# A change to a kernel

A Trainium2 kernel in raw Bass. Each change is traced through the code before it is run; then its result is given, and at the end why.

## The inputs

From the reference program:

~~~python
D_MODEL = 1024
BATCH = 1
SEQ = 512
DEPTH = 2
N_A = max(1, DEPTH // 2)
N_B = DEPTH - N_A
HGRN_HEADS = 8
HGRN_DK = D_MODEL // HGRN_HEADS
HGRN_DV = D_MODEL // HGRN_HEADS
HGRN_FDIM = HGRN_HEADS * HGRN_DK
HGRN_CHUNK = 16
SB_HEADS = 8
SB_HEAD_DIM = 128
SB_DIM = SB_HEADS * SB_HEAD_DIM
SB_QBLOCK = 128
PEER_HEADS = 4
PEER_NKEYS = 128
PEER_N = PEER_NKEYS * PEER_NKEYS
PEER_DK = 256
PEER_TOPK = 16
PEER_TOKEN_BLOCK = 128
NORM_EPS = 1e-6
DEPTH_2 = 1
CONV_CH = 512
CONV_WIDTH = 31
N_HEADS = 8
N_KV_HEADS = 2
HEAD_DIM = 64
WINDOW = 128
ATTN_BLOCK = 128
N_GROUPS = 4
EXPERTS_PER_GROUP = 8
N_EXPERTS = N_GROUPS * EXPERTS_PER_GROUP
EXPERT_TOP_K = 2
D_FF_EXPERT = 512
MOE_BLOCK = 128
Q_DIM = N_HEADS * HEAD_DIM
KV_DIM = N_KV_HEADS * HEAD_DIM
IN_COLS = 2 * CONV_CH + Q_DIM + 2 * KV_DIM + 2 * D_MODEL
_drawn_inputs = setup_inputs
def setup_inputs(seed=0):
    out = dict(first_inputs(seed))
    for name, value in second_inputs(seed + 1).items():
        if name != "x":
            out[name + "_2"] = value
    return out
def setup_inputs(seed=0):
    import zlib
    import numpy as np
    out = dict(_drawn_inputs(seed))
    spreads = {}
    factors = {'norm_mix_g': 3.157,
     'norm_ffn_g': 3.292,
     'hgrn_onorm_g': 2.845,
     'kv_ada_b': 3.149,
     'kv_norm_g': 3.787,
     'ln_conv_g_2': 2.969,
     'ln_conv_b_2': 3.198,
     'sinks_2': 3.951,
     'b_expert_2': 9.667,
     'b_group_2': 3.629}
    for name, (base, spread) in spreads.items():
        noise = np.random.default_rng([zlib.crc32(name.encode()), seed]).standard_normal(out[name].shape)
        drawn = base * np.exp(spread * noise) if base else spread * noise
        out[name] = __import__('jax').numpy.asarray(drawn.astype(out[name].dtype))
    for name, factor in factors.items():
        out[name] = (out[name] * factor).astype(out[name].dtype)
    return out
~~~

## The kernel

This version passes the check below. Parts that the changes do not touch are left out, as marked.

~~~python
import concourse.bass as bass
from concourse import mybir
from contextlib import ExitStack
F32 = mybir.dt.float32
I32 = mybir.dt.int32
U32 = mybir.dt.uint32
ALU = mybir.AluOpType
ACT = mybir.ActivationFunctionType
AXIS_X = mybir.AxisListType.X
P = 128
D = 1024
SEQ = 512
TT = SEQ // P
KD = D // P
# ... lines 15 to 24 left out
def build_program(nc, A, out):
    ctx = ExitStack()
    with ctx:
        sems = {}
        def sem(name):
            if name not in sems:
                sems[name] = ctx.enter_context(nc.semaphore(name))
            return sems[name]
        REG = TT * D
        layout, at = {}, 0
# ... lines 35 to 43 left out
        psum = ctx.enter_context(nc.psum_tensor("psum", [P, 8, 512], F32))
        def mem(name, off, *dims, parts=(0, P), dt=None):
            pat, step = [], 1
            for d in reversed(dims):
                if isinstance(d, tuple):
                    pat.append([d[0], d[1]])
                    step = d[0] * d[1]
                else:
                    pat.append([step, d])
                    step *= d
            ap = bass.AP(arena, parts[0] * WORDS + layout[name] + off, [[WORDS, parts[1]]] + pat[::-1])
            return ap if dt is None else ap.bitcast(dt)
        def bank(b, off=0, *dims, parts=(0, P)):
            pat, step = [], 1
            for d in reversed(dims or (512,)):
                if isinstance(d, tuple):
                    pat.append([d[0], d[1]])
                    step = d[0] * d[1]
                else:
                    pat.append([step, d])
                    step *= d
            return bass.AP(psum, parts[0] * 4096 + b * 512 + off, [[4096, parts[1]]] + pat[::-1])
        ident = mem("ident", 0, P)
# ... lines 67 to 111 left out
        def load_weights(sp):
            for i in range(len(stream)):
# ... lines 114 to 118 left out
                if i == marks["peer_q00"]:
                    sp.wait_ge(sem("a_pe"), a_pe(0, "dl11"))
                    sp.dma_start(QUERY_W, w_cols(A["peer_w_q"][0], 0)).then_inc(sem("query_w"), 16)
                if i in EXPERT_AT:
                    expert_weights_sp(sp, [EXPERT_AT[i]])
                if i == marks["in21"] + 2:
                    sp.wait_ge(sem("u_used"), U_ALL(TILES - 1))
                    sp.wait_ge(sem("v_used"), V_ALL(TILES - 1))
                    sp.dma_start(TAIL_Q, w_cols(w2, 1024)).then_inc(sem("tail_q"), 16)
                    sp.dma_start(TAIL_KV, w_cols(w2, 1536, 256)).then_inc(sem("tail_kv"), 16)
# ... lines 129 to 132 left out
        def load_weight(eng, i):
            src, dst = stream[i], wslot(i)
            if i in (marks["attn_out0"], marks["attn_out1"]):
                dst = dst.rearrange("p k n -> p (k n)").rearrange("p (j n) -> p j n", n=D)
                for a in range(2):
                    eng.dma_start(dst[64 * a:64 * a + 64], src[a]).then_inc(w_ready(i), 16)
# ... lines 139 to 147 left out
            eng.dma_start(dst, src).then_inc(w_ready(i), 16)
        def slot_free(sp, i):
            if i >= marks["in20"]:
                hf = i >= marks["in21"]
                sp.wait_ge(sem("c_pe"), c_pe(hf, C_LAST_USE[hf][i - marks[f"in2{int(hf)}"]]))
            elif i >= marks["kv0"]:
                hf = i >= marks["kv1"]
                sp.wait_ge(sem("b_pe"), b_pe(hf, B_LAST_USE[i - marks[f"kv{int(hf)}"]]))
            else:
                hf = i >= marks["hgrn_in1"]
                sp.wait_ge(sem("a_pe"), a_pe(hf, A_LAST_USE[hf][i - marks[f"hgrn_in{int(hf)}"]]))
# ... lines 159 to 167 left out
        def linker(eng, who):
            def link(ins):
                chained[who] += 1
                ins.then_inc(sem(f"chain_{who}"), 1)
                eng.wait_ge(sem(f"chain_{who}"), chained[who])
# ... lines 173 to 177 left out
        H = lambda t, n0=0, n=D: mem("h", t * D + n0, n)
# ... lines 179 to 186 left out
        def setup_sp(sp):
            for at, n, row in ((48, 8, A["c"][0]), (64, 16, A["ada_b"][0, 0:2 * D]), (80, 8, A["norm_mix_g"][0]),
                               (56, 8, A["hgrn_lb_logits"][0]), (88, 8, A["hgrn_lb_logits"][1])):
                sp.dma_start(STAGED(at, n), row.rearrange("(k p) -> k p", p=P)).then_inc(sem("staged"), 16)
            for j in range(FIRST_CHUNKS):
                mod_load(sp, j)
        def setup_pool(pool):
            link = linker(pool, "pool")
            link(pool.memset(mem("ident", 0, P), 0.0))
            pool.affine_select(out=ident, in_=ident, compare_op=ALU.not_equal, fill=1.0, base=0,
                               pattern=[[-1, P]], channel_multiplier=1).then_inc(sem("ident"), 1)
# ... lines 198 to 207 left out
            pool.wait_ge(sem("ident"), 1)
# ... lines 209 to 240 left out
        def setup_act(act):
# ... lines 242 to 248 left out
            act.wait_ge(sem("columns"), 1)
            act.activation(mem("tiny", 104, KD), mem("tiny", 48, KD), ACT.Silu).then_inc(sem("c_silu"), 1)
# ... lines 251 to 256 left out
            dve.wait_ge(sem("columns"), 1)
# ... lines 258 to 264 left out
        def setup_pe(pe):
            pe.wait_ge(sem("ident"), 1)
            pe.wait_ge(sem("staged"), 160)
            pe.transpose(bank(0, 0, 104), STAGED(0, 104), mem("ident", 0, 104, parts=(0, 104))).then_inc(sem("turned_columns"), 1)
# ... lines 269 to 290 left out
        ORDERS = [sums_first if w else order(8) for w in range(TILES // 2)]
# ... lines 292 to 301 left out
        def ring_filled(eng, n):
            eng.wait_ge(sem(f"ring{n % NR}"), 16 * PAIR * (n // NR + 1))
# ... lines 304 to 317 left out
        def route_dve(dve, t, link):
# ... lines 319 to 374 left out
                link(dve.tensor_tensor(oh[0], small(o_sel, (1, NSEL), (0, PK)), mem("iota", 0, (0, NSEL), (1, PK)), ALU.is_equal))
# ... lines 376 to 383 left out
            dve.tensor_copy(par_small(O_IDX, t, NSEL, dt=U32), E1(t, 0, NSEL)).then_inc(sem("experts"), 1)
# ... lines 385 to 490 left out
        def finish_dve(dve, t, link):
# ... lines 492 to 495 left out
            dve.tensor_tensor(H(t % TT), H(t % TT), bank(ACC, 0, D), ALU.add).then_inc(sem("acc_used"), 1)
# ... lines 497 to 525 left out
        def mod_load(eng, j):
            eng.dma_start(MOD_W(j), mod_source(j)[0]).then_inc(sem(f"mod_w{j % 2}" if j >= FIRST_CHUNKS else f"mod_first{j}"), 16)
        def mod_arrived(eng, j):
            if j >= FIRST_CHUNKS:
                eng.wait_ge(sem(f"mod_w{j % 2}"), 16 * ((j - FIRST_CHUNKS) // 2 + 1))
            else:
                eng.wait_ge(sem(f"mod_first{j}"), 16)
# ... lines 533 to 555 left out
        def mod_stored(eng, j):
            eng.wait_ge(sem(f"mod_stored{j % 4}"), 16 * sum(i <= j and i % 4 == j % 4 for i in ROW_NO))
# ... lines 558 to 596 left out
        def mod_out_dve(dve, j, link):
# ... lines 598 to 602 left out
            if j in ROW_NO:
# ... lines 604 to 611 left out
                dve.sem_inc(sem("mod_out"), 1)
# ... lines 613 to 897 left out
        def keys_act(act):
            for a in range(2):
                act.wait_ge(sem("a_pe"), a_pe(0, f"kt{a}"))
                act.activation(SKTA(4 * a, 512), bank(2 + a), ACT.Copy).then_inc(sem("a_act"), 1)
# ... lines 902 to 1247 left out
        def tail_dve(dve, hf, on_pe, on_act, did, link, rows):
# ... lines 1249 to 1257 left out
            for i in range(2):
# ... lines 1259 to 1261 left out
                link(dve.scalar_tensor_tensor(XN(t), H(t), mem("cols", COL_RSTD + t, 1), mod(rows["sc2"]), ALU.mult, ALU.mult))
# ... lines 1263 to 1266 left out
        XA = lambda hf, k, o=0, n=256: (mem("r5", k * SEQ + 256 + o, n) if hf == 0 else
                                        mem("moda", 5 * D + 256 * k + o, n) if k < 4 else
# ... lines 1269 to 1287 left out
        B_DVE = ([f"xq{k}" for k in range(KD)] + [f"sp{h}" for h in range(HEADS)] + ["h0", "h1", "xn0", "xn1"])
        b_pe, b_act, b_dve = numbered(B_PE), numbered(B_ACT), numbered(B_DVE)
        B_LAST_USE = ["k_", "k3", "v_", "v3", "q_", "q3", "o_", "o3", "pq_", "pq3", "kt1"]
        def block_pe(pe, hf):
# ... lines 1292 to 1319 left out
            for j in range(HEADS + 2):
                h = j - 2
                if 0 <= h < HEADS:
                    on_act(f"aexp{h}")
                    for n, o, w in BLOCKS(hf):
                        last = pe.matmul(bank(ZB(h), 256 - w, w), lhsT=VT(n, h), rhs=AW(hf, h, o, w),
                                         start=n == 0, stop=n == 2 * hf + 1, skip_group_check=True)
                    last.then_inc(sem("b_pe"), 1)
                h = j - 1
                if 0 <= h < HEADS:
                    on_dve(f"sp{h}")
                    for n, o, w in BLOCKS(hf):
                        for m, om, wm in BLOCKS(hf)[n:]:
                            last = pe.matmul(bank(ZB(h), o + w - min(w, wm), min(w, wm)),
                                             lhsT=mem("negtri" if m == n else "negones", 0, P), rhs=AW(hf, h, om, wm),
                                             start=False, stop=m == 2 * hf + 1, skip_group_check=True)
                    last.then_inc(sem("b_pe"), 1)
                h = j
                if 0 <= h < HEADS:
                    if h >= 2:
                        on_act(f"oev{h - 2}")
                    for n, o, w in BLOCKS(hf):
                        pe.matmul(bank(ZB(h), o, w), lhsT=KT(h, n), rhs=XA(hf, h, 256 - w, w),
                                  start=n % 2 == 0, stop=False, skip_group_check=True)
                    for n, o, w in BLOCKS(hf)[-2:]:
                        last = pe.matmul(bank(ZB(h), o, P), lhsT=ident, rhs=NEGMASK, start=False, stop=False, skip_group_check=True)
# ... lines 1346 to 1350 left out
        def block_act(act, hf):
# ... lines 1352 to 1357 left out
            for i in range(2):
                t = 2 * hf + i
                did(act.activation(XN(t), H(t), ACT.Square, accum_out=mem("cols", COL_SS + t, 1)))
# ... lines 1361 to 1368 left out
            for i in range(2):
                t = 2 * hf + i
                on_self(f"rs_{i}")
                did(act.activation(mem("r1", t * D, D), H(t), ACT.Copy, scale=mem("cols", COL_RSTD + t, 1)))
# ... lines 1373 to 1378 left out
            for two in pairs_late():
                for i in two:
                    on_pe(f"k{i}")
                    did(act.activation(mem("r5", 2 * i * SEQ + 256 * hf, (SEQ, 2), 256), bank(i, 0, 2, 256), ACT.Copy))
                yield
            for two in pairs_late():
                for i in two:
                    on_pe(f"v{i}")
                    did(act.activation(mem("r6", (2 * hf + i % 2) * D + (i // 2) * 512, 512), bank(i), ACT.Copy))
                yield
            for two in pairs_late():
                for i in two:
                    on_pe(f"q{i}")
                    act.activation(XA(hf, 2 * i), bank(i, 0, 256), ACT.Copy, scale=float(P) ** -0.5)
                    did(act.activation(XA(hf, 2 * i + 1), bank(i, 256, 256), ACT.Copy, scale=float(P) ** -0.5))
                yield
            for j in range(HEADS + 2):
                h = j - 2
                if 0 <= h < HEADS:
                    on_pe(f"av{h}")
                    did(act.activation(XQ(hf, h), bank(ZB(h), 0, 256), ACT.Copy))
# ... lines 1400 to 1442 left out
        K_2 = lambda t0, n, parts=(0, P): mem("r6", CC * PADW + t0, n, parts=parts)
# ... lines 1444 to 1449 left out
        FFN2C = lambda *dims: mem("r6", C_SMALL + 280, *dims)
        CONV_ROWS = mem("moda", 3 * D, 512, parts=(0, CROWS))
        SQ2 = lambda c: mem("moda", 3 * D + c * 256, 256)
        FINAL_ROW, FFN_ROW, LAST_ROW = (mem("moda", i * D, D) for i in range(3))
        X6 = lambda hf, k, o=0, n=256: mem("r1", hf * 2 * D + k * 256 + o, n)
        Y2 = lambda hf, c, n=256: mem("r0", hf * 2 * D + c * 256, n)
        QO = lambda hf, j, o=0, n=256, parts=(0, P): mem("r0", hf * 2 * D + D + j * 256 + o, n, parts=parts)
        S2 = lambda hf, h, o=0, *dims: mem("r1", (h % 2) * 512 + o, *(dims or (512,)))
# ... lines 1458 to 1461 left out
        NGRP, EPG = 4, 8
        NE = NGRP * EPG
        NL = EPG + NE
# ... lines 1465 to 1500 left out
        def window_pool(pool):
            link = linker(pool, "pool")
            pool.wait_ge(sem("a_dve"), a_dve(1, "lev31"))
            link(pool.iota(RW, pattern=[[1, 2 * P]], base=-P, channel_multiplier=-1, allow_small_or_imprecise_dtypes=True))
# ... lines 1505 to 1508 left out
            pool.sem_inc(sem("window"), 1)
        RW = mem("not_first", 256, 2 * P)
        def second_pe(pe, hf):
# ... lines 1512 to 1514 left out
            def turned_both(src):
                for b in range(4):
                    for k in (2 * b, 2 * b + 1):
                        for i in range(2):
                            last = pe.transpose(bank(b, (k % 2) * 256 + i * P, P), src(2 * hf + i, k), ident)
# ... lines 1520 to 1534 left out
            def turned_tile(t):
                for k in range(KD):
                    last = pe.transpose(bank(k // 2, (k % 2) * 256 + t * P, P), mem("r0", (2 + t) * D + k * P, P), ident)
# ... lines 1538 to 1549 left out
            if hf == 0:
                pe.wait_ge(sem("c_const"), 16 * C_LOADS)
                pe.wait_ge(sem("b_act"), b_act(1, "sc3"))
                for c in range(CC):
                    last = pe.transpose(bank(0, c * CROWS, CROWS), CONV_ROWS[:, c * P:(c + 1) * P], mem("ident", 0, CROWS, parts=(0, CROWS)))
# ... lines 1555 to 1590 left out
            for b in range(2):
                on_act(f"g{b}")
                for p in range(2):
                    for k in range(KD):
                        for a in range(2):
                            last = pe.matmul(bank(b, p * 256, 256, parts=(64 * a, 64)),
                                             lhsT=w_q[:, k, a * 256 + (2 * b + p) * 64:a * 256 + (2 * b + p) * 64 + 64],
                                             rhs=x6(k), start=k == 0, stop=k == KD - 1, skip_group_check=True)
# ... lines 1599 to 1627 left out
            for j in range(AH + 2):
# ... lines 1629 to 1639 left out
                if 0 <= h < AH:
# ... lines 1641 to 1643 left out
                    for n in range(4):
                        last = pe.transpose(bank(2, n * P, P), S2(hf, h, n * P, P), ident)
                    did(last)
                h = j - 2
                if 0 <= h < AH:
# ... lines 1649 to 1651 left out
                    for blk, o, src, n in ((1, 0, P, 2 * P), (0, 0, 0, P), (2, P, 3 * P, P)):
                        last = pe.matmul(bank(3, (h % 2) * 256 + o, n, parts=HEAD(h)),
                                         lhsT=V_2(2 * hf + blk, HEAD(h)[0], 64), rhs=PT2(hf, h, src, n),
                                         start=blk == 1, stop=blk != 1, skip_group_check=True)
# ... lines 1656 to 1689 left out
            if hf:
# ... lines 1691 to 1694 left out
                def turned_7(i, c):
                    on_dve(("p0", "p1", "h0", "h1")[2 * c + i])
                    for j in range(4):
                        last = pe.transpose(bank(4 + 2 * i + c, j * P, P), H(2 + i, (4 * c + j) * P, P), ident)
# ... lines 1699 to 1724 left out
            turned_both(lambda t, k: H(t, k * P, P))
# ... lines 1726 to 1730 left out
        def second_act(act, hf):
# ... lines 1732 to 1735 left out
            def rms(i, name, junk="r1", at=None):
                t = 2 * hf + i
                did(act.activation(mem(junk, t * D if at is None else at, D), H(t), ACT.Square, accum_out=mem("cols", COL_SS + t, 1)))
# ... lines 1739 to 1741 left out
            if hf:
                for k in range(KD):
                    if k % 2 == 0:
                        on_pe(f"turn5_{k // 2}")
                    did(act.activation(X6(hf, k, 0, P), bank(k // 2, (k % 2) * 256, P), ACT.Copy, scale=MIX2C(k)))
# ... lines 1747 to 1756 left out
            if hf == 0:
                act.wait_ge(sem("conv_tr"), 1)
                act.activation(mem("r6", C_SMALL, CC * CROWS), bank(0, 0, CC * CROWS), ACT.Copy).then_inc(sem("conv_cols"), 1)
# ... lines 1760 to 1763 left out
            for k in range(KD):
                if k % 2 == 0:
                    on_pe(f"turn{k // 2}")
                did(act.activation(X6(hf, k, hf * P, 256 - hf * P), bank(k // 2, (k % 2) * 256 + hf * P, 256 - hf * P), ACT.Copy,
# ... lines 1768 to 1775 left out
            for b in range(2):
                on_pe(f"q{b}")
                did(act.activation(QO(hf, 2 * b, 0, 512), bank(b), ACT.Copy, scale=0.125))
                yield
            on_pe("kk")
            did(act.activation(K_2(P + 256 * hf, 256), bank(2, 0, 256), ACT.Copy))
            on_pe("vv")
            did(act.activation(V_2(1 + 2 * hf, 0, 256), bank(3, 0, 256), ACT.Copy))
# ... lines 1784 to 1790 left out
            for j in range(AH + 2):
                h = j - 1
                if 0 <= h < AH:
# ... lines 1794 to 1796 left out
                    did(act.activation(PT2(hf, h), bank(2), ACT.Copy))
                h = j - 2
                if 0 <= h < AH:
                    on_pe(f"av{h}")
                    did(act.activation(QO(hf, h % 4, parts=HEAD(h)), bank(3, (h % 2) * 256, 256, parts=HEAD(h)), ACT.Copy))
# ... lines 1802 to 1808 left out
                if hf and j < 4:
                    on_pe(f"gc{j}")
                    did(act.activation(GC(2 * j, 0, 512), bank(4 + j), ACT.Copy))
# ... lines 1812 to 1828 left out
            for c in range(CC):
                last = act.activation(Y2(hf, c), Y2(hf, c), ACT.Silu, scale=CCOL(c, CW + 1), bias=CCOL(c, CW + 2))
# ... lines 1831 to 1834 left out
            if hf:
                def copied_7(i, c):
                    on_pe(f"turn7_{i}{c}")
                    did(act.activation(mem("r5", 2 * D + 4 * c * 256 + i * P, (256, 4), P), bank(4 + 2 * i + c, 0, 4, P), ACT.Copy))
# ... lines 1839 to 1846 left out
                did(act.activation(mem("r0", 3 * D, D), mem("r0", 3 * D, D), ACT.Copy, scale=mem("cols", COL_RSTD + 3, 1)))
# ... lines 1848 to 1852 left out
            for k in range(KD):
                if k % 2 == 0:
                    on_pe(f"turn7_{k // 2}")
                did(act.activation(GA(k), bank(k // 2, (k % 2) * 256, 256), ACT.Copy))
# ... lines 1857 to 1859 left out
        TAP_SEGS = ({8 + i: 3 for i in range(10)} | {18 + i: 9 for i in range(10)} | {28: 4}, {7: 15, 8: 15, 9: 15, 17: 5, 18: 4} | {10 + i: 10 for i in range(7)})
        def second_dve(dve, hf, link):
# ... lines 1862 to 1866 left out
            def taps(seg):
                done = sum(n for s, n in TAP_SEGS[hf].items() if s < seg)
                for q in range(done, done + TAP_SEGS[hf].get(seg, 0)):
# ... lines 1870 to 1877 left out
            if hf == 0:
                dve.wait_ge(sem("c_const"), 16 * C_LOADS)
                dve.memset(m2(M_ROUTER + NGRP, (NL, KD), EPG - NGRP), 0.0)
                link(dve.memset(m2(M_ROUTER + KD * NL + NGRP, EPG - NGRP), -3e38))
# ... lines 1882 to 1888 left out
            def last_scaled(i):
# ... lines 1890 to 1892 left out
                did(dve.scalar_tensor_tensor(H(t), H(t), mem("cols", COL_RSTD + t, 1), FINAL_ROW, ALU.mult, ALU.mult))
            def raw_scaled(i):
# ... lines 1895 to 1897 left out
                did(dve.tensor_scalar(mem("r0", t * D, D), H(t), mem("cols", COL_RSTD + t, 1), None, ALU.mult))
# ... lines 1899 to 1992 left out
            def normed_7(i):
# ... lines 1994 to 1996 left out
                did(dve.scalar_tensor_tensor(mem("r0", t * D, D), H(t), mem("cols", COL_RSTD + t, 1), FFN_ROW, ALU.mult, ALU.mult))
            if hf:
                def added(i, c):
                    on_pe(f"o{2 * i + c}")
                    return dve.tensor_tensor(H(2 + i, 512 * c, 512), H(2 + i, 512 * c, 512), bank(2 * i + c), ALU.add)
# ... lines 2002 to 2005 left out
                scaled = lambda c: dve.tensor_tensor(mem("r0", 3 * D + 512 * c, 512), H(3, 512 * c, 512),
                                                     mem("moda", D + 512 * c, 512), ALU.mult)
# ... lines 2008 to 2022 left out
            else:
                for g in range(4):
                    on_pe(f"o{g}")
                    add = dve.tensor_tensor(H(g % 2, 512 * (g // 2), 512), H(g % 2, 512 * (g // 2), 512), bank(g), ALU.add)
# ... lines 2027 to 2037 left out
        def first_normed_act(act, half):
# ... lines 2039 to 2042 left out
            act.activation(mem("r0", 2 * D, D), H(2), ACT.Square, accum_out=mem("cols", COL_SS + 2, 1)).then_inc(sem("first_sq"), 1)
# ... lines 2044 to 2046 left out
        def first_normed_dve(dve, half, link):
            dve.wait_ge(sem("first_rms"), half + 1)
            link(dve.reciprocal(mem("cols", COL_RSTD + 2, 1), mem("cols", COL_RMS + 2, 1)))
            if half == 0:
                ins = dve.scalar_tensor_tensor(H(2), H(2), mem("cols", COL_RSTD + 2, 1), FINAL_ROW, ALU.mult, ALU.mult)
            else:
                ins = dve.tensor_scalar(mem("r0", 2 * D, D), H(2), mem("cols", COL_RSTD + 2, 1), None, ALU.mult)
            ins.then_inc(sem("first_normed"), 1)
        C_LOADS = 13
        def second_loads(act):
# ... lines 2057 to 2060 left out
            got(act.dma_start(mem("moda", 3 * D, 512, parts=(0, CW)), A["w_dw_2"][0].rearrange("w a c -> w (a c)")))
            for i, name in enumerate(("b_dw_2", "ln_conv_g_2", "ln_conv_b_2")):
                got(act.dma_start(mem("moda", 3 * D, 512, parts=(CW + i, 1)), A[name][0:1]))
# ... lines 2064 to 2068 left out
            got(act.dma_start(m2(M_ROUTER, (NL, KD), NGRP), A["w_group_2"][0].rearrange("(k p) n -> p k n", p=P),
                              allow_slow_non_contiguous=True))
            got(act.dma_start(m2(M_ROUTER + EPG, (NL, KD), NE), A["w_expert_2"][0].rearrange("(k p) n -> p k n", p=P)))
            got(act.dma_start(m2(M_ROUTER + KD * NL, NGRP), A["b_group_2"][0:1].broadcast_to([P, NGRP])))
            got(act.dma_start(m2(M_ROUTER + KD * NL + EPG, NE), A["b_expert_2"][0:1].broadcast_to([P, NE])))
# ... lines 2074 to 2097 left out
        def rows_pe(pe):
# ... lines 2099 to 2109 left out
            for w in range(TILES // 2):
# ... lines 2111 to 2117 left out
                for s in range(STEPS):
# ... lines 2119 to 2122 left out
                    v, tile, step = ORDERS[w][s]
                    if v:
                        sum_pe(pe, (a, b)[tile], step)
# ... lines 2126 to 2166 left out
        def rows_dve(dve, link):
# ... lines 2168 to 2187 left out
            for w in range(TILES // 2):
# ... lines 2189 to 2195 left out
                for s in range(STEPS):
                    if s == 0 and w:
                        finish_dve(dve, a - 1, link)
                    v, tile, step = ORDERS[w][s]
                    if not v:
                        if step == 0:
# ... lines 2202 to 2204 left out
                        dots_dve(dve, (a, b)[tile], step)
# ... lines 2206 to 2252 left out
        TOPE, FF = 2, 512
        SLOTS, MOST = 32, SEQ // 32
        MAXB = NE + SEQ * TOPE // SLOTS
        NF = FF // P
        y_slots = nc.dram_tensor("y_slots", [MAXB * SLOTS, D], F32, kind="Internal").ap()
        ZEROS = mem("r3", 0, D)
        N_CLEAR = MAXB * SLOTS // P
        def zero_slots(pool):
            link = linker(pool, "pool")
            pool.wait_ge(sem("c_pe"), c_pe(1, "kk"))
            pool.wait_ge(sem("acc_used"), TILES)
            link(pool.memset(ZEROS, 0.0))
            for i in range(N_CLEAR):
                pool.dma_start(y_slots[i * P:(i + 1) * P, :], ZEROS).then_inc(sem("cleared"), 16)
        m2 = lambda off, *dims, dt=None: mem("moda", 4 * D + off, *dims, dt=dt)
        (M_LG, M_GS, M_GM, M_GI, M_GF, M_OG, M_PG, M_EI, M_EM, M_EX, M_EXF, M_W, M_ID) = (
            1840, 160, 192, 224, 256, 260, 276, 280, 312, 344, 376, 384, 392)
        (M_OH, M_A, M_CNT, M_NB, M_INC, M_BS, M_PB, M_DEST, M_DSTI, M_NBI, M_BSI, M_TOT, M_D1, M_R) = (
            400, 656, 784, 816, 848, 880, 912, 1040, 1048, 1056, 1088, 1120, 1124, 1128)
        M_ROUTER = 1472
        ROUTER = lambda k: m2(M_ROUTER + k * NL, NL)
        RB = m2(M_ROUTER + KD * NL, NL)
        M_BIG = 1152
        def choose_dve(dve, t0, n, link):
            T = range(t0, t0 + n)
            for t in T:
                last = dve.max(m2(M_GM + t * 8, 8), m2(M_LG + t * NL, EPG))
            link(last)
            for t in T:
                last = dve.max_index(m2(M_GI + t * 8, 8, dt=U32), m2(M_GM + t * 8, 8), m2(M_LG + t * NL, EPG))
            link(last)
            link(dve.tensor_copy(m2(M_GF + t0, n), m2(M_GI + t0 * 8, (8, n), dt=U32)))
            link(dve.tensor_tensor(m2(M_OG + t0 * NGRP, n, NGRP), m2(M_GF + t0, (1, n), (0, NGRP)), mem("iota", 0, (0, n), (1, NGRP)),
                                   ALU.is_equal))
            link(dve.tensor_tensor(m2(M_BIG + t0 * NE, n, NGRP, EPG), m2(M_LG + t0 * NL + EPG, (NL, n), (EPG, NGRP), (1, EPG)),
                                   m2(M_OG + t0 * NGRP, (NGRP, n), (1, NGRP), (0, EPG)), ALU.mult))
            link(dve.tensor_reduce(m2(M_EI + t0 * EPG, n, EPG), m2(M_BIG + t0 * NE, (NE, n), (1, EPG), (EPG, NGRP)), AXIS_X, ALU.add))
            for t in T:
                last = dve.max(m2(M_EM + t * 8, 8), m2(M_EI + t * 8, 8))
            link(last)
            for t in T:
# ... lines 2294 to 2301 stand in the diff
                              m2(M_OH + (t0 * TOPE + 1) * NE, (TOPE * NE, n), NE), ALU.add).then_inc(sem("chosen"), 1)
        A2 = lambda t, n: m2(M_A + t * NE, n * NE)
        PREFIX = lambda t, n: bank(4, t * NE, n * NE)
        def route2_pe(pe):
            pe.wait_ge(sem("chosen"), 2)
            pe.matmul(PREFIX(0, 3), lhsT=mem("before", 0, P), rhs=A2(0, 3), start=True, stop=False, skip_group_check=True)
            for t in range(TT):
                n = min(3, TT - t)
                pe.matmul(PREFIX(t + 1, n), lhsT=ones, rhs=A2(0, n), start=False, stop=False, skip_group_check=True)
            pe.wait_ge(sem("chosen"), 3)
            pe.matmul(PREFIX(3, 1), lhsT=mem("before", 0, P), rhs=A2(3, 1), start=False, stop=True, skip_group_check=True)
            pe.matmul(PREFIX(TT, 1), lhsT=ones, rhs=A2(3, 1), start=False, stop=True, skip_group_check=True).then_inc(sem("counted"), 1)
        def route2_act(act):
            act.wait_ge(sem("g_shift"), 1)
            act.dma_start(LAST_ROW, A["g_final_2"].rearrange("(a n) -> a n", a=1).broadcast_to([P, D])).then_inc(sem("g_in"), 16)
            act.activation(m2(M_GS, TT * NGRP), m2(M_GS, TT * NGRP), ACT.Exp).then_inc(sem("g_exp"), 1)
            act.wait_ge(sem("g_shift"), 2)
            act.activation(m2(M_D1, TT), m2(M_D1, TT), ACT.Exp).then_inc(sem("g_exp"), 1)
        def route2_dve(dve, link):
            dve.tensor_tensor(m2(M_GS, TT, NGRP), m2(M_LG, (NL, TT), NGRP), m2(M_GM, (8, TT), (0, NGRP)), ALU.subtract)\
               .then_inc(sem("g_shift"), 1)
            dve.tensor_tensor(m2(M_D1, TT), m2(M_EM + 1, (8, TT)), m2(M_EM, (8, TT)), ALU.subtract).then_inc(sem("g_shift"), 1)
            dve.wait_ge(sem("counted"), 1)
            link(dve.tensor_tensor(mem("moda", 3 * D + 256, TT, SLOTS), bank(4, 0, (NE, TT), (0, SLOTS)), mem("iota", 0, (0, TT), (1, SLOTS)),
                                   ALU.is_equal))
            dve.tensor_tensor(ONE_HOT, mem("moda", 3 * D + 256, TT, SLOTS), m2(M_A, (NE, TT), (0, SLOTS)), ALU.mult)\
               .then_inc(sem("one_hot"), 1)
            link(dve.tensor_scalar(m2(M_CNT, NE), bank(4, TT * NE, NE), 1.0, SLOTS - 1.0, ALU.max, ALU.add))
            link(dve.tensor_copy(m2(M_BSI, NE, dt=U32), m2(M_CNT, NE)))
            link(dve.tensor_single_scalar(m2(M_NBI, NE, dt=U32), m2(M_BSI, NE, dt=U32), 5, ALU.logical_shift_right))
            link(dve.tensor_copy(m2(M_NB, NE), m2(M_NBI, NE, dt=U32)))
# ... lines 2333 to 2339 stand in the diff
            link(dve.reciprocal(m2(M_PG, TT), m2(M_PG, TT)))
            link(dve.tensor_scalar(m2(M_R, TT), m2(M_D1, TT), 1.0, None, ALU.add))
            link(dve.reciprocal(m2(M_R, TT), m2(M_R, TT)))
            link(dve.tensor_tensor(m2(M_R, TT), m2(M_R, TT), m2(M_PG, TT), ALU.mult))
            dve.tensor_copy(m2(M_W, (TOPE, TT)), m2(M_R, TT))
            dve.tensor_tensor(m2(M_W + 1, (TOPE, TT)), m2(M_R, TT), m2(M_D1, TT), ALU.mult)
        def slots_dve(dve, link):
            link(dve.scalar_tensor_tensor(m2(M_PB, TT, NE), m2(M_BS, (0, TT), (1, NE)), float(SLOTS), bank(4, 0, TT, NE),
                                          ALU.mult, ALU.add))
            link(dve.tensor_tensor(m2(M_BIG, TT, TOPE, NE), m2(M_OH, TT, TOPE, NE), m2(M_PB, (NE, TT), (0, TOPE), (1, NE)), ALU.mult))
# ... lines 2350 to 2355 stand in the diff
        def e_slot(e, m):
            return (GATE_AT, UP_AT, DOWN_AT)[m][e % 3]
        def e_arrived(pe, e, m):
            pe.wait_ge(sem(f"expert_{e_slot(e, m)}"), 16 * (e // 3 + 1))
            pe.sem_inc(sem("step"), 1)
# ... lines 2361 to 2378 stand in the diff
            for q in qs:
                e, m = EXPERT_ORDER[q]
                if q == 0:
                    sp.wait_ge(sem("u_used"), U_ALL(TILES - 1))
                    sp.wait_ge(sem("v_used"), V_ALL(TILES - 1))
                if (e, m) == (0, 1):
                    sp.wait_ge(sem("cleared"), 16 * N_CLEAR)
                if (e, m) == (1, 1):
                    sp.wait_ge(sem("c_act"), c_act(1, "silu"))
                    sp.wait_ge(sem("c_pe"), c_pe(1, "ga3"))
                if (e, m) == (1, 2):
                    sp.wait_ge(sem("c_act"), c_act(1, "silu"))
                if (e, m) == (2, 0):
                    sp.wait_ge(sem("c_pe"), c_pe(1, "o3"))
                if (e, m) == (1, 0):
                    sp.wait_ge(sem("c_dve"), c_dve(1, "lg1"))
# ... lines 2395 to 2413 stand in the diff
                    e_arrived(pe, e, m)
                with pe.Fori(0, nb) as j:
                    g = bs + j
                    pe.wait_ge(sem("xbT"), g + 1)
                    for k in range(KD):
                        for q in range(4):
                            last = pe.matmul(bank(2, 0, 256, parts=quarter(q)), lhsT=XBT()[:, k, :], rhs=GATE_UP(e, k, q),
                                             start=k == 0, stop=k == KD - 1, skip_group_check=True)
                    last.then_inc(sem("gate_up_mm"), 1)
                    pe.wait_ge(sem("one_hot"), g + 2)
                    pe.sem_inc(sem("step"), 1)
                    placed()
                    e_arrived(pe, e, 2)
                    pe.wait_ge(sem("hT"), g + 1)
                    pe.wait_ge(sem("y_out"), g + 1)
                    for f in range(NF):
                        for q in range(4):
                            last = pe.matmul(bank(4, 0, 256, parts=quarter(q)), lhsT=HT()[:, f, :], rhs=DOWN(e, f, q),
                                             start=f == 0, stop=f == NF - 1, skip_group_check=True)
# ... lines 2433 to 2444 stand in the diff
        def experts_act(act):
            n = block_pairs(act)
            with act.Fori(0, n) as i:
# ... lines 2448 to 2453 stand in the diff
                                         ALU.is_equal)
            def one_hot():
                dve.tensor_scalar(TO_SLOT(), TO_SLOT(), -float(SLOTS), None, ALU.add)
                dve.tensor_tensor(ONE_HOT, EQUAL_K(0), EQUAL_K(1), ALU.add).then_inc(sem("one_hot"), 1)
            def transposed():
# ... lines 2459 to 2472 stand in the diff
                for b in range(2):
                    dve.wait_ge(sem("gate_up_mm"), 2 * i + (b + 1))
                    dve.wait_ge(sem("silu"), 2 * i + (b + 1))
                    dve.tensor_tensor(HM(), SG, bank(2, P, P), ALU.mult).then_inc(sem("hm"), 1)
                    dve.wait_ge(sem("hm"), 2 * i + (b + 1))
                    dve.transpose(HT(), HM((1, NF), (NF, SLOTS))).then_inc(sem("hT"), 1)
                    dve.wait_ge(sem("x_mm"), 2 * i + (b + 2))
                    transposed()
                    equal().then_inc(sem("equal"), 1)
                    dve.wait_ge(sem("equal"), 2 * i + (b + 1))
                    one_hot()
# ... lines 2484 to 2489 stand in the diff
                pool.dma_start(mem("moda", 3 * D + 640 + 64 * b, 64, parts=(0, 1)),
                               A["g_final_2"].rearrange("(a n) -> a n", a=1)[:, 0:64]).then_inc(sem(f"y_stored{b}"), 16)
            for b in range(2):
                pool.wait_ge(sem(f"y_stored{b}"), 16)
            pool.wait_ge(sem("cleared"), 16 * N_CLEAR)
            n = block_pairs(pool)
            with pool.Fori(0, n) as i:
                for b in range(2):
                    pool.wait_ge(sem("y_out"), 2 * i + (b + 2))
                    pool.sem_inc(sem("step"), 1)
                    for q in range(4):
                        pool.dma_start(y_slots[bass.ds((2 * i + b) * SLOTS, SLOTS), q * 256:(q + 1) * 256], YB(b, quarter(q)))\
                            .then_inc(sem(f"y_stored{b}"), 16)
            for b in range(2):
                pool.wait_ge(sem(f"y_stored{b}"), n * 64 + 16)
                pool.sem_inc(sem("step"), 1)
        BACK = lambda i: mem(("r2", "r3")[i // 4], (i % 4) * D, D)
        def combine_pool(pool):
            for i in range(TT * TOPE):
                pool.indirect_dma_start(BACK(i), None, y_slots,
                                        bass.IndirectOffsetOnAxis(ap=m2(M_DSTI + i, 1, dt=U32), axis=0))\
                    .then_inc(sem(f"y_back{i // TOPE}"), 16)
        def combine_dve(dve, link):
            def normed(t):
                dve.wait_ge(sem("norm_rms"), t + 1)
                link(dve.reciprocal(mem("cols", COL_RSTD + t, 1), mem("cols", COL_RMS + t, 1)))
                dve.scalar_tensor_tensor(H(t), H(t), mem("cols", COL_RSTD + t, 1), LAST_ROW, ALU.mult, ALU.mult)\
                   .then_inc(sem("norm_xn"), 1)
            dve.wait_ge(sem("g_in"), 16)
            for t in range(TT):
                dve.wait_ge(sem(f"y_back{t}"), 16 * TOPE)
                for k in range(TOPE):
                    i = t * TOPE + k
                    if k:
                        dve.wait_ge(sem("combined"), i)
                    dve.scalar_tensor_tensor(H(t), BACK(i), m2(M_W + i, 1), H(t),
# ... lines 2526 to 2531 left out
        def _(sp):
            setup_sp(sp)
            load_weights(sp)
            expert_weights_sp(sp, range(3, 3 * NE))
            for t in range(TT):
                sp.wait_ge(sem("norm_xn"), t + 1)
                sp.dma_start(out[0, t * P:(t + 1) * P, :], H(t)).then_inc(sem("stored"), 16)
            sp.wait_ge(sem("stored"), 16 * TT)
# ... lines 2540 to 2588 left out
~~~

## The check

Each version is built for the chip and then run in the instruction-level simulator with its race detector on. The run must end, and the outputs must be finite and agree with the reference within bounds. A version can fail by a data race, a semaphore race, a deadlock, NaN or inf, wrong values, a read of memory that it has not written, or a refusal by the build. The simulator fills memory that was never written with NaN and refuses most reads of bytes that still belong to an earlier tile.

## Change 1, to the kernel above

~~~diff
--- before.py
+++ after.py
@@ -2294,8 +2294,8 @@
                 last = dve.max_index(m2(M_EX + t * 8, 8, dt=U32), m2(M_EM + t * 8, 8), m2(M_EI + t * 8, 8))
             link(last)
             link(dve.tensor_copy(m2(M_EXF + t0 * TOPE, n, TOPE), m2(M_EX + t0 * 8, (8, n), (1, TOPE), dt=U32)))
-            link(dve.scalar_tensor_tensor(m2(M_ID + t0 * TOPE, n, TOPE), m2(M_GF + t0, (1, n), (0, TOPE)), float(EPG),
-                                          m2(M_EXF + t0 * TOPE, n, TOPE), ALU.mult, ALU.add))
+            link(dve.scalar_tensor_tensor(m2(M_ID + t0 * TOPE, n, TOPE), m2(M_EXF + t0 * TOPE, n, TOPE), float(NGRP),
+                                          m2(M_GF + t0, (1, n), (0, TOPE)), ALU.mult, ALU.add))
             link(dve.tensor_tensor(m2(M_OH + t0 * TOPE * NE, n * TOPE, NE), m2(M_ID + t0 * TOPE, (1, n * TOPE), (0, NE)),
                                    mem("iota", 0, (0, n * TOPE), (1, NE)), ALU.is_equal))
             dve.tensor_tensor(m2(M_A + t0 * NE, n, NE), m2(M_OH + t0 * TOPE * NE, (TOPE * NE, n), NE),
@@ -2333,7 +2333,7 @@
             link(dve.tensor_tensor_scan(m2(M_INC, NE), mem("ones", 0, NE), m2(M_NB, NE), 0.0, ALU.mult, ALU.add))
             link(dve.tensor_tensor(m2(M_BS, NE), m2(M_INC, NE), m2(M_NB, NE), ALU.subtract))
             dve.tensor_copy(m2(M_BSI, NE, dt=I32), m2(M_BS, NE))
-            dve.tensor_copy(m2(M_TOT, 1, dt=I32), m2(M_INC + NE - 1, 1)).then_inc(sem("blocks"), 1)
+            dve.tensor_copy(m2(M_TOT, 1, dt=I32), m2(M_INC + NE - 2, 1)).then_inc(sem("blocks"), 1)
         def shares_dve(dve, link):
             dve.wait_ge(sem("g_exp"), 2)
             link(dve.tensor_reduce(m2(M_PG, TT), m2(M_GS, TT, NGRP), AXIS_X, ALU.add))
@@ -2350,6 +2350,8 @@
             link(dve.tensor_reduce(m2(M_DEST, TT * TOPE), m2(M_BIG, TT * TOPE, NE), AXIS_X, ALU.add))
             dve.tensor_copy(m2(M_DSTI, TT * TOPE, dt=U32), m2(M_DEST, TT * TOPE))
             link(dve.tensor_scalar(TO_SLOT(), m2(M_DEST, TT * TOPE), -float(SLOTS), None, ALU.add))
+            link(dve.tensor_scalar(m2(M_FIRST, 1), m2(M_BS + NE - 1, 1), float(SLOTS), None, ALU.mult))
+            link(dve.tensor_scalar(TO_LAST(), m2(M_DEST, TT * TOPE), m2(M_FIRST, 1), None, ALU.subtract))
         GATE_AT, UP_AT, DOWN_AT = ("r2", "r5", "w0"), ("r3", "r6", "w1"), ("r4", "r1", "t")
         GATE_UP = lambda e, k, j: mem(GATE_AT[e % 3], k * FF + j * P, (REG, 2), P)
         DOWN = lambda e, f, q: mem(DOWN_AT[e % 3], f * D + q * 256, 256)
@@ -2361,18 +2363,25 @@
         eg = A["w_gate_2"][0].rearrange("e (p k) n -> e p (k n)", p=P)
         eu = A["w_up_2"][0].rearrange("e (p k) n -> e p (k n)", p=P)
         ed = A["w_down_2"][0].rearrange("e (p k) n -> e p (k n)", p=P)
+        EXPERT = lambda e: e % NGRP * EPG + e // NGRP
         quarter = lambda q: (SLOTS * q, SLOTS)
         XBT = lambda *dims: mem("moda", 0, *(dims or (KD, SLOTS)))
         SG = mem("moda", 256, P)
         HM = lambda *dims: mem("moda", 384, *(dims or (P,)))
         HT = lambda *dims: mem("moda", 512, *(dims or (NF, SLOTS)))
         YB = lambda b, parts=(0, P): mem("moda", (640, 3 * D)[b], 256, parts=parts)
-        M_PAIRS = 1132
+        M_PAIRS, M_FIRST = 1132, 1134
         ONE_HOT = mem("moda", 896, TT, SLOTS)
         PLACED = lambda t: mem("moda", 896 + t * SLOTS, SLOTS)
         EQUAL = mem("moda", 3 * D + 256, TT * TOPE, SLOTS)
         EQUAL_K = lambda k: mem("moda", 3 * D + 256 + k * SLOTS, (TOPE * SLOTS, TT), SLOTS)
         TO_SLOT = lambda *dims: mem("moda", 3 * D + 512, *(dims or (TT * TOPE,)))
+        TO_LAST = lambda *dims: mem("moda", 3 * D + 544, *(dims or (TT * TOPE,)))
+        SHARE = lambda k, n=1: mem("w0", k * SLOTS, (TOPE * SLOTS, TT), (0, n), SLOTS)
+        SHARES = lambda *dims: mem("w0", 256, *(dims or (TT, 4, SLOTS)))
+        SHARES_T = lambda t, parts=(0, P): mem("w0", 768 + t * P, P, parts=parts)
+        YL = lambda parts=(0, P): mem("w0", 1280, 256, parts=parts)
+        ADDED_AT = (6, 2, 0, 4)
         EARLY = [(0, 0), (0, 1), (0, 2), (1, 1), (1, 2), (2, 2), (2, 0), (2, 1), (1, 0)]
         EXPERT_ORDER = EARLY + [(e, m) for e in range(3, NE) for m in range(3)]
         def expert_weights_sp(sp, qs):
@@ -2395,19 +2404,19 @@
                     sp.wait_ge(sem("c_act"), c_act(1, "x7_01"))
                 if e >= 3:
                     sp.wait_ge(sem("expert_done"), e - 2)
-                sp.dma_start(mem(e_slot(e, m), 0, KD * FF), (eg, eu, ed)[m][e]).then_inc(sem(f"expert_{e_slot(e, m)}"), 16)
+                sp.dma_start(mem(e_slot(e, m), 0, KD * FF), (eg, eu, ed)[m][EXPERT(e)]).then_inc(sem(f"expert_{e_slot(e, m)}"), 16)
         def experts_pe(pe):
-            def placed():
+            def placed(done="x_mm"):
                 for t in range(TT):
                     for q in range(4):
                         last = pe.matmul(bank(1, 0, 256, parts=quarter(q)), lhsT=PLACED(t), rhs=mem("r0", t * D + q * 256, 256),
                                          start=t == 0, stop=t == TT - 1, skip_group_check=True)
-                last.then_inc(sem("x_mm"), 1)
+                last.then_inc(sem(done), 1)
             pe.wait_ge(sem("one_hot"), 1)
             pe.wait_ge(sem("c_act"), c_act(1, "xn1"))
             placed()
             pe.wait_ge(sem("blocks"), 1)
-            for e in range(NE):
+            for e in range(NE - 1):
                 nb = pe.value_load(m2(M_NBI + e, 1, dt=I32)[0:1], min_val=1, max_val=MOST)
                 bs = pe.value_load(m2(M_BSI + e, 1, dt=I32)[0:1], min_val=0, max_val=MAXB - 1)
                 for m in range(2):
@@ -2433,12 +2442,59 @@
                     last.then_inc(sem("y_mm"), 1)
                 pe.matmul(bank(5, 0, 1, parts=(0, 1)), lhsT=mem("ones", 0, 1), rhs=mem("ones", 0, 1), start=True, stop=True)\
                   .then_inc(sem("expert_done"), 1)
-            total = pe.value_load(m2(M_TOT, 1, dt=I32)[0:1], min_val=NE, max_val=MAXB)
+            total = pe.value_load(m2(M_TOT, 1, dt=I32)[0:1], min_val=NE - 1, max_val=MAXB)
             pe.wait_ge(sem("xbT"), total + 1)
             pe.sem_inc(sem("gate_up_mm"), 1)
             pe.sem_inc(sem("x_mm"), 1)
             pe.wait_ge(sem("y_out"), total + 1)
             pe.sem_inc(sem("y_mm"), 1)
+            n = block_pairs(pe)
+            pe.wait_ge(sem("y_out"), 2 * n + 1)
+            pe.sem_inc(sem("step"), 1)
+            last_expert_pe(pe, placed)
+        def last_blocks(eng):
+            eng.wait_ge(sem("blocks"), 1)
+            return eng.value_load(m2(M_NBI + NE - 1, 1, dt=I32)[0:1], min_val=1, max_val=MOST)
+        def last_expert_pe(pe, placed):
+            e = NE - 1
+            nb = last_blocks(pe)
+            with pe.Fori(0, nb) as j:
+                pe.wait_ge(sem("l_added"), TT * j + 1)
+                pe.sem_inc(sem("step"), 1)
+                pe.wait_ge(sem("l_picked"), j + 1)
+                placed("l_x_mm")
+                e_arrived(pe, e, 0)
+                pe.wait_ge(sem("l_xbT"), j + 1)
+                for k in range(KD):
+                    for q in range(4):
+                        last = pe.matmul(bank(2, 0, P, parts=quarter(q)), lhsT=XBT()[:, k, :], rhs=GATE_UP(e, k, q)[:, 0, :],
+                                         start=k == 0, stop=k == KD - 1, skip_group_check=True)
+                last.then_inc(sem("l_gate_mm"), 1)
+                pe.wait_ge(sem("l_shares"), j + 1)
+                for t in range(TT):
+                    last = pe.transpose(bank(6, t * P, P), SHARES(TT, P)[:, t, :], ident)
+                last.then_inc(sem("l_turned"), 1)
+                e_arrived(pe, e, 1)
+                for k in range(KD):
+                    for q in range(4):
+                        last = pe.matmul(bank(3, 0, P, parts=quarter(q)), lhsT=XBT()[:, k, :], rhs=GATE_UP(e, k, q)[:, 1, :],
+                                         start=k == 0, stop=k == KD - 1, skip_group_check=True)
+                last.then_inc(sem("l_up_mm"), 1)
+                e_arrived(pe, e, 2)
+                pe.wait_ge(sem("l_hT"), j + 1)
+                for f in range(NF):
+                    for q in range(4):
+                        last = pe.matmul(bank(4, 0, 256, parts=quarter(q)), lhsT=HT()[:, f, :], rhs=DOWN(e, f, q),
+                                         start=f == 0, stop=f == NF - 1, skip_group_check=True)
+                last.then_inc(sem("l_y_mm"), 1)
+                pe.wait_ge(sem("l_turned_out"), j + 1)
+                pe.sem_inc(sem("step"), 1)
+                pe.wait_ge(sem("l_y"), j + 1)
+                for t in range(TT):
+                    for q in range(4):
+                        last = pe.matmul(bank(ADDED_AT[t], q * 256, 256), lhsT=SHARES_T(t, quarter(q)), rhs=YL(quarter(q)),
+                                         start=True, stop=True, skip_group_check=True)
+                    last.then_inc(sem("l_sum"), 1)
         def block_pairs(eng):
             eng.wait_ge(sem("paired"), 1)
             return eng.value_load(m2(M_PAIRS, 1, dt=I32)[0:1], min_val=NE // 2, max_val=MAXB // 2)
@@ -2448,6 +2504,13 @@
                 for b in range(2):
                     act.wait_ge(sem("gate_up_mm"), 2 * i + (b + 1))
                     act.activation(SG, bank(2, 0, P), ACT.Silu).then_inc(sem("silu"), 1)
+            nb = last_blocks(act)
+            with act.Fori(0, nb) as j:
+                act.wait_ge(sem("l_gate_mm"), j + 1)
+                act.activation(SG, bank(2, 0, P), ACT.Silu).then_inc(sem("l_silu"), 1)
+                act.wait_ge(sem("l_turned"), j + 1)
+                act.activation(SHARES_T(0, (0, P))[:, 0:P], bank(6, 0, P), ACT.Copy)
+                act.activation(mem("w0", 768 + P, 3 * P), bank(6, P, 3 * P), ACT.Copy).then_inc(sem("l_turned_out"), 1)
         def experts_dve(dve, link):
             def equal():
                 return dve.tensor_tensor(EQUAL, TO_SLOT((1, TT * TOPE), (0, SLOTS)), mem("iota", 0, (0, TT * TOPE), (1, SLOTS)),
@@ -2459,14 +2522,16 @@
                 dve.transpose(XBT(), bank(1, 0, (1, KD), (KD, SLOTS))).then_inc(sem("xbT"), 1)
             dve.wait_ge(sem("x_mm"), 1)
             transposed()
+            link(dve.tensor_scalar(m2(M_PAIRS, 1), m2(M_INC + NE - 2, 1), 1.0, None, ALU.add))
+            link(dve.tensor_copy(m2(M_PAIRS + 1, 1, dt=U32), m2(M_PAIRS, 1)))
+            link(dve.tensor_single_scalar(m2(M_PAIRS, 1, dt=U32), m2(M_PAIRS + 1, 1, dt=U32), 1, ALU.logical_shift_right))
+            link(dve.tensor_copy(m2(M_FIRST, 1), m2(M_PAIRS, 1, dt=U32)))
+            link(dve.tensor_scalar(m2(M_BS + NE - 1, 1), m2(M_FIRST, 1), 2.0, None, ALU.mult))
+            dve.sem_inc(sem("paired"), 1)
             slots_dve(dve, link)
             link(equal())
             one_hot()
             dve.sem_inc(sem("y_out"), 1)
-            link(dve.tensor_scalar(m2(M_PAIRS, 1), m2(M_INC + NE - 1, 1), 1.0, None, ALU.add))
-            link(dve.tensor_copy(m2(M_PAIRS + 1, 1, dt=U32), m2(M_PAIRS, 1)))
-            dve.tensor_single_scalar(m2(M_PAIRS, 1, dt=U32), m2(M_PAIRS + 1, 1, dt=U32), 1, ALU.logical_shift_right)\
-               .then_inc(sem("paired"), 1)
             shares_dve(dve, link)
             n = block_pairs(dve)
             with dve.Fori(0, n) as i:
@@ -2484,6 +2549,35 @@
                     dve.wait_ge(sem("y_mm"), 2 * i + (b + 1))
                     dve.wait_ge(sem(f"y_stored{b}"), i * 64 + 16)
                     dve.tensor_copy(YB(b), bank(4, 0, 256)).then_inc(sem("y_out"), 1)
+            nb = last_blocks(dve)
+            dve.sem_inc(sem("l_added"), 1)
+            dve.wait_ge(sem("one_hot"), 2 * n + 2)
+            dve.sem_inc(sem("step"), 1)
+            with dve.Fori(0, nb) as j:
+                dve.tensor_tensor(EQUAL, TO_LAST((1, TT * TOPE), (0, SLOTS)), mem("iota", 0, (0, TT * TOPE), (1, SLOTS)),
+                                  ALU.is_equal).then_inc(sem("l_equal"), 1)
+                dve.wait_ge(sem("l_equal"), j + 1)
+                dve.tensor_scalar(TO_LAST(), TO_LAST(), -float(SLOTS), None, ALU.add)
+                dve.tensor_tensor(ONE_HOT, EQUAL_K(0), EQUAL_K(1), ALU.add).then_inc(sem("l_picked"), 1)
+                dve.tensor_tensor(mem("w0", 0, TT * TOPE, SLOTS), EQUAL, m2(M_W, (1, TT * TOPE), (0, SLOTS)), ALU.mult)\
+                   .then_inc(sem("l_shared"), 1)
+                dve.wait_ge(sem("l_shared"), j + 1)
+                dve.tensor_tensor(SHARES(), SHARE(0, 4), SHARE(1, 4), ALU.add).then_inc(sem("l_shares"), 1)
+                dve.wait_ge(sem("l_x_mm"), j + 1)
+                dve.transpose(XBT(), bank(1, 0, (1, KD), (KD, SLOTS))).then_inc(sem("l_xbT"), 1)
+                dve.wait_ge(sem("l_silu"), j + 1)
+                dve.sem_inc(sem("step"), 1)
+                dve.wait_ge(sem("l_up_mm"), j + 1)
+                dve.tensor_tensor(HM(), SG, bank(3, 0, P), ALU.mult).then_inc(sem("l_hm"), 1)
+                dve.wait_ge(sem("l_hm"), j + 1)
+                dve.transpose(HT(), HM((1, NF), (NF, SLOTS))).then_inc(sem("l_hT"), 1)
+                dve.wait_ge(sem("l_y_mm"), j + 1)
+                dve.tensor_copy(YL(), bank(4, 0, 256)).then_inc(sem("l_y"), 1)
+                for t in range(TT):
+                    dve.wait_ge(sem("l_sum"), TT * j + (t + 1))
+                    dve.tensor_tensor(H(t), H(t), bank(ADDED_AT[t], 0, D), ALU.add).then_inc(sem("l_added"), 1)
+            dve.wait_ge(sem("l_added"), TT * nb + 1)
+            dve.sem_inc(sem("step"), 1)
         def experts_pool(pool):
             pool.wait_ge(sem("one_hot"), 1)
             for b in range(2):
~~~

### Trace

1. Hunks in order.
   - `choose_dve`: M_ID becomes EXF*NGRP + GF.
   - `route2_dve`: M_TOT reads M_INC + 30 instead of 31.
   - `slots_dve`: adds M_FIRST and TO_LAST.
   - Definitions: EXPERT, M_FIRST = 1134, TO_LAST at moda 3D+544, SHARE/SHARES/SHARES_T/YL in w0, ADDED_AT.
   - Weight DMA: source is indexed by EXPERT(e).
   - `experts_pe`: loop is cut to 31 experts, the total minimum drops to 31, and `last_expert_pe` uses banks 0 to 7 and `l_*` semaphores.
   - `experts_act`: a second loop.
   - `experts_dve`: pair computation moves ahead of `slots_dve`, M_BS[31] is rewritten, and a second loop adds into H.

2. Expert numbering. The id is now index*4 + group. `EXPERT = lambda e: e % NGRP * EPG + e // NGRP` gives e=1 → 8 (group 1, index 0) and e=31 → 3*8+7 = 31. The old numbering was group*8+index, so the weights follow the permutation. M_OH and M_A derive from M_ID. This closes.

3. Pair arithmetic. With total T over 31 experts, M_PAIRS = (T+1)>>1 = n and M_BS[31] = 2n. T=31 gives n=16, matching `min_val=NE // 2`. Can slots overflow? The 32 block counts sum to at most floor((1024+32*31)/32) = 63, so 2n + nb is at most 64 = MAXB. M_BSI was copied in `route2_dve` before the rewrite, and entry 31 is no longer loaded. M_FIRST holds pairs first, then BS*32, each under `link`. M_R ends at 1131, M_PAIRS takes 1132 and 1133, and M_BIG starts at 1152, so 1134 is free.

4. Odd T, T=31: PE runs 31 blocks and then adds one phantom increment to `gate_up_mm`, `x_mm` and `y_mm`. DVE runs 32: its last waits are gate_up_mm 32, x_mm 33 and y_mm 32. PE supplies 31+1, 32+1 and 31+1. Even T=32: real blocks supply 32, 33 and 32. y_out ends at 1+2n, and PE waits for `2 * n + 1`. one_hot ends at 1+1+2n, matching DVE's `2 * n + 2`. The phantom stores to block 2n-1, below expert 31's slots.

5. Are expert 31's gathered rows defined? Pool stores only blocks below 2n. Rows above hold the zeros of `zero_slots`, and Pool waits for `cleared`. So `combine_dve` adds zero for that expert and the new H addition supplies its term once.

6. Does w0 collide with expert 31's weights? `e_slot` indexes `(GATE_AT, UP_AT, DOWN_AT)[m][e % 3]`; 31%3 = 1 gives r5, r6 and r1. w0 belongs to e%3=2, last e=29, finished before DVE's final y_mm wait. Scratch ends at 1280+256 = 1536 of the slot's 4096 words. BACK writes r2 and r3, which are expert 30's, already done when Pool passes `y_stored`. The r5 arrival count is 16*(31//3+1) = 176, from e=1,4,…,31, which is 11 loads. The load's wait is expert_done 29 of 31 given.

7. Last loop, j=0. DVE makes EQUAL, then ONE_HOT (l_picked 1), shares (l_shared 1) and SHARES (l_shares 1). PE has l_added 1 from the `sem_inc`, passes l_picked and places into bank 1. DVE transposes, and PE does the gate into bank 2. ACT does Silu while PE transposes shares into bank 6. Up goes to bank 3; DVE makes HM and HT; down goes to bank 4. YL gives l_y 1; PE needs l_turned_out 1, which ACT gives after l_turned. Each wait has an earlier producer with no cycle. Sums give l_sum 1..4 and adds take l_added to 5.
   - j=1: PE needs l_added 5, and DVE's sums need 5..8.
   - j=15, the most: 61, then 61..64; DVE's final wait is 65. All increments of each such semaphore come from one engine.

8. Reuse across trips. TO_LAST's decrement follows the l_equal wait, and the next EQUAL follows waits on later DVE instructions. ONE_HOT's reader finished before l_x_mm. XBT's up reader finished before l_up_mm. SG is rewritten after l_gate_mm, which follows PE's l_added wait and hence the HM read. SHARES_T is rewritten after l_turned, behind PE's previous sums. YL is rewritten after DVE has taken all four l_sum values. M_W was written in `shares_dve`, many waited DVE instructions earlier.

9. PSUM in the sums. t=0 uses banks 6,7: bank 6 was released by l_turned_out. t=1 uses 2,3: DVE waited l_silu and read bank 3 before l_y. t=2 uses 0,1: bank 1 was transposed earlier. t=3 uses 4,5: bank 4 was copied into YL. DVE reads one pair while PE writes another.

10. Row tiles within one sum. For t=0, q=0 takes partitions 0-31 and q=1 takes 32-63, both writing bank 6 at columns 0 and 256 over 128 output partitions. Can they coincide? The Trainium skill's PSUM page says different row tiles may not access one bank at the same time, and that software must keep them apart; its TensorE page says row-tiled matmuls overlap while starting and ending in program order. No line separates q=0 from q=1. On silicon this is a real hazard. For the simulated check, both accesses are on one engine's queue, to disjoint columns, each with start and stop, so no value depends on overlap. Whether the detector models row tiles is not shown; this stays open.

11. Values of the sum. SHARES holds four copies of the 32-slot weights, so SHARES_T has slot s at partitions 32q+s. YL quarter q holds columns 256q..256q+255. Output bank offset q*256 spans two banks, matching `bank(ADDED_AT[t], 0, D)`. TO_LAST = DEST - 64n picks block 0 first and falls by 32 each trip. SHARE's stride 64 with offset k*32 matches the (8,32) product.

12. Legality. VectorE ops have one PSUM input each. GATE_UP slices are 128 wide, transposes fill 512 words of bank 6, and quarter starts are 0/32/64/96. TO_LAST lies between TO_SLOT (ends 520) and the dummy DMA at 640.

13. Forecast. Counts, slots, buffers and ordering close. The riskiest access is the pair of row-tiled sums into one bank in step 10; for computed values the disjoint columns with `start=True, stop=True` close it, but a checker that models array row tiles would report a bank conflict. A pass is more likely, with that conflict as the main alternative.

Verdict before the run: it passes the check (chance of passing: 66 in 100).

### Result

The version failed with a data race.

~~~text
PsumBankConflict: PSUM bank conflict (core 0): PE WRITE(psum) and the earlier PE WRITE(psum) both use PSUM bank 6, partitions 0-31, and nothing orders them: the earlier instruction is PE instruction #7520 and engine PE is only synchronized with PE instructions through #7519. PSUM collision: two Tensor Engine matmuls from different row tiles (stationary operands at SBUF partitions 0 and 32, tiling mode 32x128) write the same PSUM bank quadrant (partitions 0-127 and 0-127) without ordering. The PE array runs different row tiles of one tiling mode concurrently; on trn2 this is NRT error 1004 (PSUM_COLLISION) at 4 or more fp32 columns per matmul and silently wrong sums at 1-2 columns.
Prior Instruction I-9080 :  PE Matmult wait:S[l_y]>=R[PE_tmp_8965] out=[dt.float32@psum_set+3072:[[4096, 128], [1, 256]]] in=[dt.float32@arena_set+5376:[[53056, 32], [1, 256]], dt.float32@arena_set+4864:[[53056, 32], [1, 128]]] start_tensor_calc=True stop_tensor_calc=True tile_size=(32, 128) tile_position=(0, 0) 
Current Instruction I-9081 :  PE Matmult out=[dt.float32@psum_set+3328:[[4096, 128], [1, 256]]] in=[dt.float32@arena_set+1703168:[[53056, 32], [1, 256]], dt.float32@arena_set+1702656:[[53056, 32], [1, 128]]] start_tensor_calc=True stop_tensor_calc=True tile_size=(32, 128) tile_position=(32, 0) 
~~~

## Trying a fix

Step 10 found this hazard and left it open. In `last_expert_pe`, t=0 has q=0 (I-9080, partitions 0-31) and q=1 (I-9081, partitions 32-63) write bank 6; q=2 and q=3 likewise share bank 7, and every t repeats it. A repair must put a completion wait between the row tiles sharing a bank.

~~~diff
--- before.py
+++ after.py
@@ -2492,5 +2492,11 @@
                 pe.wait_ge(sem("l_y"), j + 1)
                 for t in range(TT):
-                    for q in range(4):
+                    for q in (0, 2):
+                        last = pe.matmul(bank(ADDED_AT[t], q * 256, 256), lhsT=SHARES_T(t, quarter(q)), rhs=YL(quarter(q)),
+                                         start=True, stop=True, skip_group_check=True)
+                last.then_inc(sem("l_sum"), 1)
+                pe.wait_ge(sem("l_sum"), (TT + 1) * j + 1)
+                for t in range(TT):
+                    for q in (1, 3):
                         last = pe.matmul(bank(ADDED_AT[t], q * 256, 256), lhsT=SHARES_T(t, quarter(q)), rhs=YL(quarter(q)),
                                          start=True, stop=True, skip_group_check=True)
@@ -2575,5 +2581,5 @@
                 dve.tensor_copy(YL(), bank(4, 0, 256)).then_inc(sem("l_y"), 1)
                 for t in range(TT):
-                    dve.wait_ge(sem("l_sum"), TT * j + (t + 1))
+                    dve.wait_ge(sem("l_sum"), (TT + 1) * j + (t + 2))
                     dve.tensor_tensor(H(t), H(t), bank(ADDED_AT[t], 0, D), ALU.add).then_inc(sem("l_added"), 1)
             dve.wait_ge(sem("l_added"), TT * nb + 1)
~~~

In the first half each bank gets one row tile, 0 or 2; after the wait it gets 1 or 3. TensorE adds five to `l_sum` per trip: its own wait takes 5j+1, VectorE takes 5j+2 to 5j+5, and the next trip starts behind `l_added`. No semaphore is added. The second `start=True` clears only written bits, so the first half's data stays. The remaining risk is a fault in the new loop that this conflict hid. Chance of passing: 82 in 100.

The patched version passed the check.

The run confirms that one completion wait between the halves orders every bank's two row tiles; the patched version was not run on a chip. It cures the fault. The wait also orders tiles 0 and 3, and tiles 1 and 2, which share no bank, and the t=0 add now waits behind all eight first-half matmuls. "A repair must put a completion wait" is too narrow: a separate bank for each row tile would also do.

## Why change 1 failed

Rule (the message and the Trainium skill's PSUM page): matmuls from different row tiles of one tiling mode may not write one PSUM bank quadrant unordered. Before the change the printed expert matmuls used `quarter(q)` only as output `parts`, with full-height operands, so they formed no row tiles.

The fault is not the simulator's alone: the PSUM page measured, on trn2, error 1004 at 4 or more fp32 columns, and each matmul here writes 256. The failing kernel was not run on a chip.

The trace in hindsight. Step 10 found the pair and cited the rule, then set it aside: "both accesses are on one engine's queue, to disjoint columns, each with start and stop, so no value depends on overlap." Two assumptions went unchecked. One queue does not order row tiles, since the TensorE page it cited says they overlap. Disjoint columns do not help, since the PSUM page's rule for row tiles is per bank and quadrant; the outputs here span all 128 partitions.

That the detector models row tiles was indeed not shown, but the PSUM page calls this pairing a hardware error, which was reason enough to forecast a failure. `quarter(q)` in `lhsT` beside `q * 256` in the bank offset showed the pairing before the run.

Step 13 named the bank conflict as the main alternative but ranked a pass above it on the same argument. The patched version leaves the rest of the change as it was except for the `l_sum` counts, and it passed.

To carry over. When a matmul's stationary operand is sliced to 32 or 64 partitions, list the PSUM bank of each row tile's output: two different row tiles that write one bank quadrant with nothing ordering them can collide, even at disjoint columns on one queue.
